# A change to a kernel

A Trainium2 kernel in Tile. Each change is traced through the code before it is run; then its result is given, and at the end why.

## The inputs

From the reference program:

~~~python
D_MODEL = 1024
BATCH = 1
SEQ = 1024
DEPTH = 1
SB_HEADS = 8
SB_HEAD_DIM = 64
SB_WIDTH = SB_HEADS * SB_HEAD_DIM
Q_BLOCK = 128
CONV_GROUPS = 8
CONV_GROUP_DIM = 64
CONV_WIDTH = CONV_GROUPS * CONV_GROUP_DIM
CONV_KSIZE = 3
N_BRANCHES = 2
N_GROUPS = 4
EXPERTS_PER_GROUP = 8
N_EXPERTS = N_GROUPS * EXPERTS_PER_GROUP
TOP_K_IN_GROUP = 2
D_EXPERT = 256
NORM_EPS = 1e-6
IN_SIZES = (SB_WIDTH, SB_WIDTH, SB_WIDTH, CONV_WIDTH, CONV_WIDTH, CONV_WIDTH, D_MODEL, D_MODEL)
IN_PROJ_WIDTH = sum(IN_SIZES)
IN_SPLITS = tuple(int(s) for s in np.cumsum(IN_SIZES)[:-1])
kernel_name = "hybrid_stickbreak_shortconv_hmoe"
_drawn_inputs = setup_inputs
def setup_inputs(seed: int = 0) -> dict:
    key = jax.random.key(seed)
    ks = jax.random.split(key, 20)
    f32 = jnp.float32
    nrm = lambda k, shape, fan_in: jax.random.normal(k, shape, f32) * (fan_in ** -0.5)
    gain = lambda k, shape: 1.0 + 0.05 * jax.random.normal(k, shape, f32)
    return {
        "x": jax.random.normal(ks[0], (BATCH, SEQ, D_MODEL), f32),
        "norm_mix_g": gain(ks[1], (DEPTH, D_MODEL)),
        "w_in": nrm(ks[2], (DEPTH, D_MODEL, IN_PROJ_WIDTH), D_MODEL),
        "q_norm_g": gain(ks[3], (DEPTH, SB_HEAD_DIM)),
        "k_norm_g": gain(ks[4], (DEPTH, SB_HEAD_DIM)),
        "conv_w": nrm(ks[5], (DEPTH, CONV_KSIZE, CONV_WIDTH), CONV_KSIZE),
        "w_sb_branch": nrm(ks[6], (DEPTH, SB_WIDTH, D_MODEL), SB_WIDTH),
        "w_conv_branch": nrm(ks[7], (DEPTH, CONV_WIDTH, D_MODEL), CONV_WIDTH),
        "w_out": nrm(ks[8], (DEPTH, D_MODEL, D_MODEL), D_MODEL),
        "norm_ffn_g": gain(ks[9], (DEPTH, D_MODEL)),
        "w_router_group": nrm(ks[10], (DEPTH, D_MODEL, N_GROUPS), D_MODEL),
        "b_router_group": 0.01 * jax.random.normal(ks[11], (DEPTH, N_GROUPS), f32),
        "w_router_expert": nrm(ks[12], (DEPTH, D_MODEL, N_EXPERTS), D_MODEL),
        "b_router_expert": 0.01 * jax.random.normal(ks[13], (DEPTH, N_EXPERTS), f32),
        "w_gate_e": nrm(ks[14], (DEPTH, N_EXPERTS, D_MODEL, D_EXPERT), D_MODEL),
        "w_up_e": nrm(ks[15], (DEPTH, N_EXPERTS, D_MODEL, D_EXPERT), D_MODEL),
        "w_down_e": nrm(ks[16], (DEPTH, N_EXPERTS, D_EXPERT, D_MODEL), D_EXPERT),
    }
def setup_inputs(seed=0):
    import zlib
    import numpy as np
    out = dict(_drawn_inputs(seed))
    spreads = {}
    factors = {'q_norm_g': 2.741, 'k_norm_g': 3.267, 'b_router_group': 4.12, 'b_router_expert': 3.675}
    for name, (base, spread) in spreads.items():
        noise = np.random.default_rng([zlib.crc32(name.encode()), seed]).standard_normal(out[name].shape)
        drawn = base * np.exp(spread * noise) if base else spread * noise
        out[name] = __import__('jax').numpy.asarray(drawn.astype(out[name].dtype))
    for name, factor in factors.items():
        out[name] = (out[name] * factor).astype(out[name].dtype)
    return out
~~~

## The kernel

This version passes the check below.

~~~python
from contextlib import ExitStack
import concourse.bass as bass
import concourse.tile as tile
from concourse import mybir
from concourse._compat import with_exitstack
import concourse._compat as _compat
def _warn_once_fixed(msg, *args, **kwargs):
    pass
_compat.warn_once_per_call_stack = _warn_once_fixed
_compat.log.warn_once_per_call_stack = _warn_once_fixed
try:
    bass.log.warn_once_per_call_stack = _warn_once_fixed
except Exception:
    pass
F32 = mybir.dt.float32
F32R = mybir.dt.float32r
BF16 = mybir.dt.bfloat16
I32 = mybir.dt.int32
AF = mybir.ActivationFunctionType
OP = mybir.AluOpType
AX = mybir.AxisListType
D = 1024
N = 1024
NH = 8
DH = 64
NE = 32
DE = 256
EPS = 1e-6
SLOTS = 96
NEG = -1.0e30
@with_exitstack
def tile_hybrid_block(
    ctx: ExitStack,
    tc: tile.TileContext,
    x, norm_mix_g, w_in, q_norm_g, k_norm_g, conv_w, w_sb_branch, w_conv_branch,
    w_out, norm_ffn_g, w_router_group, b_router_group, w_router_expert,
    b_router_expert, w_gate_e, w_up_e, w_down_e, out,
):
    nc = tc.nc
    V, S, G, T, Y = nc.vector, nc.scalar, nc.gpsimd, nc.tensor, nc.sync
    ctx.enter_context(tc.manual_schedule())
    def pool(name, side="left", bufs=1, space=None):
        kw = dict(space=space) if space is not None else dict(reuse_waits="tile")
        return tc.alloc_tile_pool(name=name, bufs=bufs, side=side, **kw)
    consts = pool("consts")
    psum = pool("psum", space=bass.MemoryType.PSUM)
    dram = pool("dram", space=bass.MemoryType.DRAM)
    PS = psum.tile([128, 8, 512], F32, name="PS")
    h2d = dram.tile([N, D], F32, name="h2d")
    x2 = x.rearrange("b n d -> (b n) d")
    win = w_in[0]
    def mm(o, a, b, start, stop):
        T.matmul(o, a, b, start=start, stop=stop)
    def mm3(o, aH, aL, bH, bL, start, stop):
        mm(o, aH, bH, start, False)
        mm(o, aH, bL, False, False)
        mm(o, aL, bH, False, stop)
    def bcast_row(ap, n):
        return bass.AP(tensor=ap.tensor, offset=ap.offset, ap=[[0, 128], [1, n]])
    wp = pool("wp")
    WH = wp.tile([128, 3072], F32R, name="WH")
    WL = wp.tile([128, 3072], F32R, name="WL")
    WH3 = WH.rearrange("p (k j c) -> p k j c", k=8, j=3)
    WL3 = WL.rearrange("p (k j c) -> p k j c", k=8, j=3)
    brp = pool("brp", bufs=2)
    vtp = pool("vtp")
    VT0 = vtp.tile([128, 8, 2, 128], F32R, name="vt0")
    hTp = pool("hT")
    hH = hTp.tile([128, 8, N], F32R, name="hH")
    hL = hTp.tile([128, 8, N], F32R, name="hL")
    xp = pool("xp", side="right")
    XT = [xp.tile([128, D], F32, name=f"x{t}") for t in range(8)]
    XN = [xp.tile([128, D], F32, name=f"xn{t}") for t in range(2)]
    xsq = xp.tile([128, D], F32, name="xsq")
    Y.dma_start(XT[0], x2[0:128, :])
    jp = consts.tile([128, 256], F32, name="jp")
    G.iota(jp, pattern=[[1, 256]], base=0, channel_multiplier=-1, allow_small_or_imprecise_dtypes=True)
    for t in range(1, 8):
        G.dma_start(XT[t], x2[t * 128:(t + 1) * 128, :])
    identF = consts.tile([128, 128], F32, name="identF")
    V.tensor_scalar(identF, jp[:, 0:128], 0.0, None, op0=OP.is_equal)
    identR = consts.tile([128, 128], F32R, name="identR")
    V.tensor_copy(identR, identF)
    identB = consts.tile([128, 128], BF16, name="identB")
    V.tensor_copy(identB, identF)
    maskB = consts.tile([128, 256], BF16, name="maskB")
    V.tensor_scalar(maskB, jp, 0.0, NEG, op0=OP.is_ge, op1=OP.mult)
    beforeB = consts.tile([128, 128], BF16, name="beforeB")
    V.tensor_scalar(beforeB, jp[:, 0:128], 0.0, None, op0=OP.is_gt)
    onesB = consts.tile([128, 128], BF16, name="onesB")
    V.memset(onesB, 1.0)
    rows = consts.tile([28, 128], F32, name="rows")
    Y.dma_start(rows[0:8], norm_mix_g[0].rearrange("(k p) -> k p", p=128))
    Y.dma_start(rows[8:20], conv_w[0].rearrange("j (b c) -> (j b) c", c=128))
    Y.dma_start(rows[20:28], norm_ffn_g[0].rearrange("(k p) -> k p", p=128))
    gq = consts.tile([128, 2, DH], F32, name="gq")
    Y.dma_start(gq[:, 0], bcast_row(q_norm_g, DH))
    Y.dma_start(gq[:, 1], bcast_row(k_norm_g, DH))
    cols = consts.tile([128, 28], F32, name="cols")
    T.transpose(PS[:, 7, 0:28], rows, identF[0:28, 0:28])
    V.tensor_copy(cols, PS[:, 7, 0:28])
    g1 = cols[:, 0:8]
    gqk = consts.tile([128, DH], F32, name="gqk")
    V.scalar_tensor_tensor(gqk, gq[:, 0], DH ** -0.5, gq[:, 1], op0=OP.mult, op1=OP.mult)
    def cw(j, b):
        return cols[:, 8 + 4 * j + b:9 + 4 * j + b]
    nrA = consts.tile([128, 16], F32, name="nrA")
    nrM = consts.tile([128, 16], F32, name="nrM")
    def rsqrt(y, ss, n, count, V=V):
        m, a = nrM[:, :n], nrA[:, :n]
        V.tensor_scalar(m, ss, 1.0 / count, EPS, op0=OP.mult, op1=OP.add)
        V.tensor_scalar(y.bitcast(I32), m.bitcast(I32), -0.5, float(0x5F3759DF), op0=OP.mult, op1=OP.add)
        for _ in range(3):
            V.tensor_mul(a, y, y)
            if V is G:
                V.tensor_mul(a, a, m)
                V.tensor_scalar(a, a, -0.5, 1.5, op0=OP.mult, op1=OP.add)
                V.tensor_mul(y, a, y)
            else:
                V.scalar_tensor_tensor(a, a, -0.5, m, op0=OP.mult, op1=OP.mult)
                V.scalar_tensor_tensor(y, a, 1.5, y, op0=OP.add, op1=OP.mult)
    WR = {}
    def w3_load(idx, kk):
        base, i = (0, idx) if idx < 4 else (1536, idx - 4)
        r = brp.tile([128, 1024], F32, name="br")
        v = r[:, 0:768].rearrange("p (k j c) -> p k j c", k=2, j=3)
        for a in range(2):
            k = 2 * kk + a
            src = win[k * 128:(k + 1) * 128, base:base + 1536].rearrange("p (j c) -> p j c", j=3)
            Y.dma_start(v[:, a], src[:, :, i * 128:(i + 1) * 128])
        WR[idx, kk] = v
    def w3_split(idx, k):
        r = WR[idx, k // 2][:, k % 2]
        S.activation(WH3[:, k], r, AF.Copy, scale=g1[:, k:k + 1])
        V.scalar_tensor_tensor(WL3[:, k], r, g1[:, k:k + 1], WH3[:, k], op0=OP.mult, op1=OP.subtract)
        if k in (1, 3):
            w3_load(idx, k // 2 + 2)
    xss = xp.tile([128, 8], F32, name="xss")
    xrs = xp.tile([128, 8], F32, name="xrs")
    def norm1a(t):
        S.activation(xsq, XT[t], AF.Square, accum_out=xss[:, t:t + 1])
        rsqrt(xrs[:, t:t + 1], xss[:, t:t + 1], 1, D)
        V.tensor_scalar(XN[t % 2], XT[t], xrs[:, t:t + 1], None, op0=OP.mult)
    def norm1b(t):
        xn = XN[t % 2]
        pb = PS[:, 2 * (t % 2):2 * (t % 2) + 2, :].rearrange("p b (k c) -> p (b k) c", c=128)
        for k in range(8):
            T.transpose(pb[:, k], xn[:, k * 128:(k + 1) * 128], identF)
        tsl = slice(t * 128, (t + 1) * 128)
        S.activation(hH[:, :, tsl], pb, AF.Copy)
        V.tensor_sub(hL[:, :, tsl], pb, hH[:, :, tsl])
    ep = pool("ep")
    raw = ep.tile([128, 8, 256], F32, name="raw")
    qsq = ep.tile([128, 2, 256], F32, name="qsq")
    qss = ep.tile([128, 8, 4], F32, name="qss")
    qrs = ep.tile([128, 8, 4], F32, name="qrs")
    SETS = [ep.tile([128, 3, N], F32R, name=f"set{i}") for i in range(2)]
    VT = [VT0, ep.tile([128, 8, 2, 128], F32R, name="vt1")]
    ST = [ep.tile([128, 2, 384], F32R, name=f"st{i}") for i in range(2)]
    def qkv_gen(p, banks):
        vt = VT[p % 2]
        for t in range(8):
            b = banks[t % len(banks)]
            o = PS[:, b, 0:384]
            tsl = slice(t * 128, (t + 1) * 128)
            for k in range(8):
                mm3(o, hH[:, k, tsl], hL[:, k, tsl], WH[:, k * 384:(k + 1) * 384],
                    WL[:, k * 384:(k + 1) * 384], k == 0, k == 7)
                if t == 6 and k < 2:
                    w3_load(p + 1, k)
                if t == 7:
                    w3_split(p + 1, k)
                yield 0.49
            S.activation(raw[:, t], o[:, 0:256], AF.Copy)
            S.activation(qsq[:, t % 2], o[:, 0:256], AF.Square)
            pv = o[:, 256:384].rearrange("p (h d) -> p h d", h=2)
            vf = vt[:, t].rearrange("p h d -> p (h d)")
            vh = bass.AP(tensor=vf.tensor, offset=vf.offset, ap=[vf.ap[0], [192, 2], [1, 64]])
            vl = bass.AP(tensor=vf.tensor, offset=vf.offset + 64, ap=[vf.ap[0], [64, 2], [1, 64]])
            S.activation(vh, pv, AF.Copy)
            V.tensor_sub(vl, pv, vh)
            V.tensor_reduce(qss[:, t], qsq[:, t % 2].rearrange("p (g d) -> p g d", d=64), axis=AX.X, op=OP.add)
            if t % 2 == 1:
                h2_ = slice(t - 1, t + 1)
                rs = qrs[:, h2_].rearrange("p t g -> p (t g)")
                rsqrt(rs, qss[:, h2_].rearrange("p t g -> p (t g)"), 8, DH, G)
                rv = raw[:, h2_].rearrange("p t (g d) -> p (t g) d", d=64)
                G.tensor_mul(rv, rv, rs[:, :, None].to_broadcast([128, 8, 64]))
                for a in range(2):
                    qv = raw[:, t - 1 + a, 0:128].rearrange("p (g d) -> p g d", d=64)
                    G.tensor_mul(qv, qv, gqk[:, None, :].to_broadcast([128, 2, 64]))
            yield 0.0
    def prep_stage(h, bt):
        c = 64 * (h % 2)
        t0 = 2 * bt
        st = ST[bt % 2]
        qn = raw[:, t0:t0 + 2, c:c + 64]
        S.activation(st[:, :, 0:64], qn, AF.Copy)
        V.tensor_sub(st[:, :, 64:128], qn, st[:, :, 0:64])
        kn = raw[:, t0:t0 + 2, 128 + c:192 + c][:, :, None, :].to_broadcast([128, 2, 2, 64])
        kh = st[:, :, 128:256].rearrange("p t (u d) -> p t u d", u=2)
        kl = st[:, :, 256:384].rearrange("p t (u d) -> p t u d", u=2)
        S.activation(kh, kn, AF.Copy)
        V.tensor_sub(kl, kn, kh)
    def prep_tr(h, bt, a):
        st = ST[bt % 2]
        pb = PS[:, 7, 0:384].rearrange("p (j c) -> p j c", j=3)
        for j in range(3):
            T.transpose(pb[:, j].bitcast(F32R), st[:, a, j * 128:(j + 1) * 128], identR)
        tsl = slice((2 * bt + a) * 128, (2 * bt + a + 1) * 128)
        S.activation(SETS[h % 2][:, :, tsl], pb, AF.Copy)
    prepped = {}
    def pair_fill(p, main):
        ev = {}
        def at(i, f, *a):
            ev.setdefault(i, []).append((f, a))
        def prep_at(h, bt, i0, i1, i2):
            at(i0, prep_stage, h, bt)
            at(i1, prep_tr, h, bt, 0)
            at(i2, prep_tr, h, bt, 1)
            at(i2, prepped.__setitem__, (h, bt), True)
        h = 2 * p + 1
        if h > 0:
            prep_at(h, 0, 0, 3, 6)
            prep_at(h, 1, 4, 9, 12)
            prep_at(h, 2, 10, 15, 18)
            prep_at(h, 3, 16, 21, 24)
        h += 1
        if h < NH:
            prep_at(h, 0, 54, 57, 60)
            prep_at(h, 1, 58, 62, 65)
            prep_at(h, 2, 63, 67, 70)
            prep_at(h, 3, 78, 81, 83)
        i = 0
        for c in main:
            for f, a in ev.pop(i, []):
                f(*a)
                c += 0.1
            yield c
            i += 1
        while ev:
            for f, a in ev.pop(i, []):
                f(*a)
            yield 0.5
            i += 1
    def conv_gen(banks):
        rf = raw.rearrange("p t c -> p (t c)")
        cc, cu = rf[:, 0:N], rf[:, N:2 * N]
        vf = VT0.rearrange("p t h d -> p (t h d)")
        nb = 0
        for j in (1, 2, 0):
            for half in range(2):
                hs = slice(half * 512, (half + 1) * 512)
                ps = PS[:, banks[nb % len(banks)], :]
                nb += 1
                for k in range(8):
                    mm3(ps, WH3[:, k, j, :], WL3[:, k, j, :], hH[:, k, hs], hL[:, k, hs], k == 0, k == 7)
                    yield 0.65
                if j == 1:
                    S.activation(cc[:, hs], ps, AF.Copy)
                elif j == 2:
                    V.tensor_mul(cu[:, hs], cc[:, hs], ps)
                else:
                    V.tensor_mul(cc[:, hs], cc[:, hs], ps)
                    S.activation(vf[:, hs], cc[:, hs], AF.Copy)
                    V.tensor_sub(vf[:, N + half * 512:N + (half + 1) * 512], cc[:, hs], vf[:, hs])
                yield 0.0
            if j == 2:
                conv_taps(V, cc, cu, 0)
    def conv_taps(E, y, cu, b):
        E.tensor_scalar(y, cu, cw(2, b), None, op0=OP.mult)
        E.scalar_tensor_tensor(y[:, 1:N], cu[:, 0:N - 1], cw(1, b), y[:, 1:N], op0=OP.mult, op1=OP.add)
        E.scalar_tensor_tensor(y[:, 2:N], cu[:, 0:N - 2], cw(0, b), y[:, 2:N], op0=OP.mult, op1=OP.add)
    class Fill:
        def __init__(self):
            self.q = []
            self.debt = 0.0
        def add(self, g):
            self.q.append(g)
        def run(self, cost):
            self.debt += cost
            while self.q and self.debt > 0:
                try:
                    self.debt -= next(self.q[0])
                except StopIteration:
                    self.q.pop(0)
            if not self.q:
                self.debt = 0.0
        def drain(self):
            while self.q:
                for _ in self.q[0]:
                    pass
                self.q.pop(0)
            self.debt = 0.0
        def until(self, cond):
            while self.q and not cond():
                self.run(max(0.01, 0.01 - self.debt))
    fill = Fill()
    def att_units(h):
        us = []
        for i in range(4):
            w = [256, 512, 256, 512][i]
            cm = 1 if i >= 2 else 0
            for c in range(cm, -1, -1):
                us.append((h, i, c, w if c == cm else 512, c == cm))
        return us
    state = {"sp": 0, "n": 0}
    def s1(n, u):
        h, i, c, w, diag = u
        st = SETS[h % 2]
        z = PS[:, 0:2, 0:w]
        for j in range(2):
            t = 2 * i + j
            zj = z[:, j]
            qs = st[:, 0, t * 128:(t + 1) * 128]
            for v in range(2):
                mm(zj, qs, st[:, 1 + v, 512 * c:512 * c + w], v == 0, v == 1 and not diag)
            if diag:
                if j == 0:
                    mm(zj[:, w - 256:w], identB, maskB, False, True)
                else:
                    mm(zj[:, w - 128:w], identB, maskB[:, 0:128], False, True)
        P, B = PT[n % 2], BT[n % 3]
        S.activation(P[:, :, 0:w], z, AF.Sigmoid, scale=-1.0)
        S.activation(B[:, :, 0:w], z, AF.Sigmoid)
    def s2_scan(n, u):
        h, i, c, w, diag = u
        P = PT[n % 2]
        if diag:
            V.memset(P[:, :, w:w + 1], 1.0)
        for j in range(2):
            pr = P[:, j, 0:w][:, ::-1]
            V.tensor_tensor_scan(pr, pr, pr, 1.0 if diag else P[:, j, w:w + 1], op0=OP.mult, op1=OP.bypass)
        if c:
            V.tensor_copy(PT[(n + 1) % 2][:, :, 512:513], P[:, :, 0:1])
    def s2_mul(n, u):
        w = u[3]
        P, B = PT[n % 2], BT[n % 3]
        V.tensor_mul(B[:, :, 0:w], B[:, :, 0:w], P[:, :, 1:w + 1])
    def s3(n, u, nxt, nxt2, budget):
        h, i, c, w, diag = u
        B = BT[n % 3]
        vt = VT[(h // 2) % 2]
        av = PS[:, 6, 0:256]
        hl = []
        for sp in range(w // 256):
            tr = 4 + state["sp"] % 2
            ahl = AHL[state["sp"] % 3]
            state["sp"] += 1
            for sj in range(2):
                for j in range(2):
                    T.transpose(PS[:, tr, (sj * 2 + j) * 128:(sj * 2 + j + 1) * 128],
                                B[:, j, (sp * 2 + sj) * 128:(sp * 2 + sj + 1) * 128], identF)
            S.activation(ahl[:, 0], PS[:, tr], AF.Copy)
            hl.append((tr, ahl))
        tr, ahl = hl[0]
        V.tensor_sub(ahl[:, 1], PS[:, tr], ahl[:, 0])
        fill.run(budget / 3)
        if nxt2:
            s1(n + 2, nxt2)
        if nxt:
            s2_scan(n + 1, nxt)
        for tr, ahl in hl[1:]:
            V.tensor_sub(ahl[:, 1], PS[:, tr], ahl[:, 0])
        if nxt:
            s2_mul(n + 1, nxt)
        fill.run(budget / 3)
        for sp, (tr, ahl) in enumerate(hl):
            for sj in range(2):
                s = 4 * c + 2 * sp + sj
                for v in range(2):
                    mm(av, vt[:, s, h % 2, :], ahl[:, v, sj * 256:(sj + 1) * 256],
                       diag and sp == 0 and sj == 0 and v == 0,
                       c == 0 and sp == w // 256 - 1 and sj == 1 and v == 1)
        if c == 0:
            m = slice(64 * (h % 2), 64 * (h % 2) + 64)
            o = slice(64 - 64 * (h % 2), 128 - 64 * (h % 2))
            S.activation(AVT[m], av[o], AF.Copy)
            V.tensor_add(attF[m, h // 2, i * 256:(i + 1) * 256], av[m], AVT[m])
        fill.run(budget / 3)
    norm1a(0)
    for k in range(2):
        w3_load(0, k)
    norm1b(0)
    for k in range(8):
        w3_split(0, k)
    norm1a(1)
    norm1b(1)
    norm1a(2)
    g0 = pair_fill(-1, qkv_gen(0, [4, 5, 6]))
    i = 0
    for t in range(8):
        if t + 3 < 8:
            norm1a(t + 3)
        for _ in range(9):
            next(g0, None)
        if t + 2 < 8:
            norm1b(t + 2)
    for _ in g0:
        pass
    xp.release()
    attp = pool("attF", side="right")
    attF = attp.tile([128, 4, N], F32, name="attF")
    ap = pool("ap")
    PT = [ap.tile([128, 2, 516], F32, name=f"pt{i}") for i in range(2)]
    BT = [ap.tile([128, 2, 512], F32, name=f"bt{i}") for i in range(3)]
    AHL = [ap.tile([128, 2, 512], F32R, name=f"ahl{i}") for i in range(3)]
    AVT = ap.tile([128, 256], F32, name="avt")
    UN = []
    for h in range(NH):
        UN += att_units(h)
    cost = {256: 0.55, 512: 1.0}
    per_pair = 2 * sum(cost[u[3]] for u in att_units(0))
    FILL = 50.0
    def unit(n):
        return UN[n] if n < len(UN) else None
    s1(0, UN[0])
    s1(1, UN[1])
    s2_scan(0, UN[0])
    s2_mul(0, UN[0])
    for n, u in enumerate(UN):
        h = u[0]
        if h % 2 == 0 and (n == 0 or UN[n - 1][0] != h):
            p = h // 2
            fill.add(pair_fill(p, qkv_gen(p + 1, [2, 3]) if p < 3 else conv_gen([2, 3])))
        nx2 = unit(n + 2)
        if nx2 and nx2[0] != UN[n + 1][0]:
            fill.until(lambda: all((nx2[0], bt) in prepped for bt in range(4)))
        s3(n, u, unit(n + 1), nx2, FILL * cost[u[3]] / per_pair)
    fill.drain()
    ap.release()
    ep.release()
    hTq = hTp
    hlp = pool("hlp")
    aH = hlp.tile([128, 4, N], F32R, name="aH")
    aL = hlp.tile([128, 4, N], F32R, name="aL")
    c3 = hlp.tile([128, 2, 3, N], F32R, name="c3")
    v0 = VT0.rearrange("p t h d -> p (t h d)")
    cH = [v0[:, 0:N]] + [c3[:, 0, b] for b in range(3)]
    cL = [v0[:, N:2 * N]] + [c3[:, 1, b] for b in range(3)]
    class Job:
        pass
    jobs = []
    def job(src, nk, gain, mH, mL, post):
        j = Job()
        j.src, j.nk, j.gain, j.mH, j.mL, j.post = src, nk, gain, mH, mL, post
        j.slot = len(jobs) % 3
        jobs.append(j)
    def job_load(j):
        nk = j.nk
        rt = brp.tile([128, 1024], F32, name="br")
        r = rt.rearrange("p (k c) -> p k c", c=128)
        Y.dma_start(r[:, 0:nk], j.src.rearrange("(k p) c -> p k c", p=128))
        j.wH = WH[:, j.slot * 1024:(j.slot + 1) * 1024].rearrange("p (k c) -> p k c", c=128)
        j.wL = WL[:, j.slot * 1024:(j.slot + 1) * 1024].rearrange("p (k c) -> p k c", c=128)
        if j.gain:
            for k in range(nk):
                S.activation(j.wH[:, k], r[:, k], AF.Copy, scale=g1[:, k:k + 1])
                V.scalar_tensor_tensor(j.wL[:, k], r[:, k], g1[:, k:k + 1], j.wH[:, k],
                                       op0=OP.mult, op1=OP.subtract)
        else:
            S.activation(j.wH[:, 0:nk], r[:, 0:nk], AF.Copy)
            V.tensor_sub(j.wL[:, 0:nk], r[:, 0:nk], j.wH[:, 0:nk])
    def job_mm(j, pair):
        for k in range(j.nk):
            seq = ((j.wH, j.mH), (j.wH, j.mL), (j.wL, j.mH))
            for q, (w, m) in enumerate(seq):
                for half in range(2):
                    mm(PS[:, 2 * pair + half, :], w[:, k], m[k][:, half * 512:(half + 1) * 512],
                       k == 0 and q == 0, k == j.nk - 1 and q == 2)
        j.post(PS[:, 2 * pair:2 * pair + 2, :].rearrange("p b c -> p (b c)"))
    hHk = [hH[:, k] for k in range(8)]
    hLk = [hL[:, k] for k in range(8)]
    aHk = [aH[:, k] for k in range(4)]
    aLk = [aL[:, k] for k in range(4)]
    cp = pool("cp", bufs=2)
    cst = {}
    def conv_jobs(b):
        def post_c(ps):
            cst["cc"] = cp.tile([128, N], F32, name="cc")
            S.activation(cst["cc"], ps, AF.Copy)
        def post_u(ps):
            cu = cp.tile([128, N], F32, name="cu")
            V.tensor_mul(cu, cst["cc"], ps)
            conv_taps(V, cst["cc"], cu, b)
        def post_b(ps):
            y = cst["cc"]
            V.tensor_mul(y, y, ps)
            S.activation(cH[b], y, AF.Copy)
            V.tensor_sub(cL[b], y, cH[b])
        for base, post in ((2048, post_c), (2560, post_u), (1536, post_b)):
            c0 = base + b * 128
            job(win[:, c0:c0 + 128], 8, True, hHk, hLk, post)
    mst = {}
    def merge_jobs(b):
        blk = slice(b * 128, (b + 1) * 128)
        def post_gb(ps):
            mst["b"] = mst["mp"].tile([128, N], F32, name="sgb")
            S.activation(mst["b"], ps, AF.Sigmoid)
        def post_bb(ps):
            V.tensor_mul(mst["b"], mst["b"], ps)
        def post_ga(ps):
            mst["a"] = mst["mp"].tile([128, N], F32, name="sga")
            S.activation(mst["a"], ps, AF.Sigmoid)
        def post_ba(ps):
            V.tensor_mul(mst["a"], mst["a"], ps)
            (G if b < 7 else V).tensor_add(mst["mg"][:, :, b, :], mst["a"].rearrange("p (t c) -> p t c", c=128),
                                         mst["b"].rearrange("p (t c) -> p t c", c=128))
        js = [(win[:, 4096 + b * 128:4096 + (b + 1) * 128], 8, True, hHk, hLk, post_gb),
              (w_conv_branch[0][:, blk], 4, False, cH, cL, post_bb),
              (win[:, 3072 + b * 128:3072 + (b + 1) * 128], 8, True, hHk, hLk, post_ga),
              (w_sb_branch[0][:, blk], 4, False, aHk, aLk, post_ba)]
        for q in (0, 1, 2, 3) if b < 7 else (0, 2, 1, 3):
            job(*js[q])
    for b in range(1, 4):
        conv_jobs(b)
    for b in range(8):
        merge_jobs(b)
    job_load(jobs[0])
    job_load(jobs[1])
    for p in range(4):
        S.activation(aH[:, p], attF[:, p], AF.Copy)
        V.tensor_sub(aL[:, p], attF[:, p], aH[:, p])
    attp.release()
    OW = {}
    hHf = hH.rearrange("p k n -> p (k n)")
    hLf = hL.rearrange("p k n -> p (k n)")
    MHL = [hLf[:, i * 2048:(i + 1) * 2048].rearrange("p (v b c) -> p v b c", v=2, b=8) for i in (1, 2)]
    MHL.append(VT0.rearrange("p t h d -> p (t h d)").rearrange("p (v b c) -> p v b c", v=2, b=8))
    def out_w(k):
        r = brp.tile([128, 1024], F32, name="br")
        Y.dma_start(r, w_out[0][k * 128:(k + 1) * 128, :])
        if k < 3:
            sl = slice(1024 * ((len(jobs) + k) % 3), 1024 * ((len(jobs) + k) % 3) + 1024)
            OW[k] = (WH[:, sl], WL[:, sl])
        else:
            v = hHf[:, (k - 3) * 2048:(k - 2) * 2048] if k < 7 else hLf[:, 0:2048]
            OW[k] = (v[:, 0:1024], v[:, 1024:2048])
        S.activation(OW[k][0], r, AF.Copy)
        V.tensor_sub(OW[k][1], r, OW[k][0])
    def merged_hl(t, b0=0, b1=8):
        m = MHL[t % 3]
        S.activation(m[:, 0, b0:b1], MG[:, t, b0:b1], AF.Copy)
        V.tensor_sub(m[:, 1, b0:b1], MG[:, t, b0:b1], m[:, 0, b0:b1])
    NCJ = 9
    for n, j in enumerate(jobs):
        if n == NCJ:
            cp.release()
            mgp = pool("mgp", side="right")
            MG = mgp.tile([128, 8, 8, 128], F32, name="mg")
            mst["mg"] = MG
            mst["mp"] = pool("mp", side="right")
        if n + 2 < len(jobs):
            job_load(jobs[n + 2])
        elif n == len(jobs) - 2:
            out_w(0)
            merged_hl(0, 0, 7)
            out_w(3)
            merged_hl(1, 0, 7)
            out_w(4)
        else:
            out_w(1)
            out_w(5)
            out_w(6)
        job_mm(j, n % 4)
    OUT_K = (0, 3, 4, 1, 5, 6, 2, 7)
    merged_hl(0, 7, 8)
    merged_hl(1, 7, 8)
    out_w(2)
    out_w(7)
    mst["mp"].release()
    hlp.release()
    rc = pool("rc", side="right")
    OHA = rc.tile([128, NE], F32, name="oha")
    OHB = rc.tile([128, NE], BF16, name="ohb")
    RK = rc.tile([128, 16], F32, name="rk")
    GE = rc.tile([128, 16], F32, name="ge")
    iot = rc.tile([128, 128], F32, name="iot")
    G.iota(iot, pattern=[[1, 128]], base=0, channel_multiplier=0, allow_small_or_imprecise_dtypes=True)
    iog = rc.tile([128, 4, 8], F32, name="iog")
    G.iota(iog, pattern=[[1, 4], [0, 8]], base=0, channel_multiplier=0, allow_small_or_imprecise_dtypes=True)
    tok = rc.tile([128, 8], F32, name="tok")
    G.iota(tok, pattern=[[128, 8]], base=1, channel_multiplier=1, allow_small_or_imprecise_dtypes=True)
    dumpc = rc.tile([128, 1], F32, name="dumpc")
    G.iota(dumpc, pattern=[[0, 1]], base=N + 1, channel_multiplier=1, allow_small_or_imprecise_dtypes=True)
    idx = rc.tile([128, NE], I32, name="idx")
    slw = rc.tile([128, 2, NE], F32, name="slw")
    wsl, rsl = slw[:, 0], slw[:, 1]
    TW = rc.tile([128, 16, 3], F32, name="TW")
    incl = rc.tile([128, NE], F32, name="incl")
    nxi = rc.tile([1, 1], I32, name="nxi")
    V.memset(OHA, 0.0)
    chunks = []
    for e in range(NE):
        chunks += [(e, i) for i in range(4)]
        if e >= 1:
            chunks += [(e - 1, 4), (e - 1, 5)]
    chunks += [(NE - 1, 4), (NE - 1, 5)]
    CH = []
    lst = {"n": 0}
    def load_chunk(r, i, wg, wu, wd, Y=Y):
        if i < 4:
            v = r.rearrange("p (k j c) -> p k j c", k=2, j=2)
            for j, w in enumerate((wg, wu)):
                Y.dma_start(v[:, :, j], w[i * 256:(i + 1) * 256].rearrange("(k p) c -> p k c", p=128))
        else:
            Y.dma_start(r, wd[(i - 4) * 128:(i - 3) * 128])
    def load_upto(n, ring=0, Y=Y):
        while lst["n"] < min(n, len(chunks)):
            e, i = chunks[lst["n"]]
            load_chunk(CH[lst["n"] % (ring or len(chunks))], i, w_gate_e[0, e], w_up_e[0, e], w_down_e[0, e], Y)
            lst["n"] += 1
    NCA, NCB, NPRE = 6, 16, 8
    NC = NCA + 10 + NCB
    cha = pool("cha", side="right")
    CH += [cha.tile([128, 1024], F32, name=f"cha{i}") for i in range(NCA)]
    op = pool("op", side="right")
    XR = [op.tile([128, D], F32, name=f"xr{i}") for i in range(4)]
    HX = [op.tile([128, D], F32, name=f"hx{i}") for i in range(2)]
    X1T = op.tile([128, 8, 128], F32, name="x1t")
    g2 = op.tile([128, D], F32, name="g2")
    sqj = op.tile([128, D], BF16, name="sqj")
    n2s = op.tile([128, 16], F32, name="n2s")
    n2r = op.tile([128, 8], F32, name="n2r")
    wr = op.tile([128, 8, 36], F32, name="wrt")
    rb = op.tile([128, 36], F32, name="rb")
    LG = [op.tile([128, 40], F32, name=f"lg{i}") for i in range(2)]
    def load_x(t):
        Y.dma_start(XR[t % 4], x2[t * 128:(t + 1) * 128, :])
    load_x(0)
    load_x(1)
    Y.dma_start(wr[:, :, 0:32], w_router_expert[0].rearrange("(k p) c -> p k c", p=128))
    Y.dma_start(wr[:, :, 32:36], w_router_group[0].rearrange("(k p) c -> p k c", p=128))
    Y.dma_start(g2, bcast_row(norm_ffn_g, D))
    Y.dma_start(rb[:, 0:32], bcast_row(b_router_expert, 32))
    Y.dma_start(rb[:, 32:36], bcast_row(b_router_group, 4))
    G.tensor_mul(wr, wr, cols[:, 20:28][:, :, None].to_broadcast([128, 8, 36]))
    zrow = X1T.rearrange("p k c -> p (k c)")
    G.memset(zrow, 0.0)
    Y.dma_start(out[N:N + 128, :], zrow)
    for i in range(2):
        G.memset(LG[i][:, 36:40], -3.0e38)
    load_x(2)
    load_upto(NCA)
    def out_mm(t, k, halves=(0, 1)):
        m, (wh, wl) = MHL[t % 3], OW[k]
        for half in halves:
            hs = slice(half * 512, (half + 1) * 512)
            mm3(PS[:, 2 * (t % 2) + half, :], m[:, 0, k], m[:, 1, k], wh[:, hs], wl[:, hs],
                k == OUT_K[0], k == OUT_K[-1])
    sm = pool("sm", side="right", bufs=2)
    RNK = PS[:, 6, 64:96]
    TAB = PS[0:SLOTS, 7, 0:3 * NE]
    pb = PS[:, 4:6, :].rearrange("p b (k c) -> p (b k) c", c=128)
    st = {}
    def add_x(t, half):
        hs = slice(half * 512, (half + 1) * 512)
        xr = XR[t % 4][:, hs]
        V.tensor_add(xr, xr, PS[:, 2 * (t % 2) + half, :])
        S.activation(sqj[:, hs], xr, AF.Square, accum_out=n2s[:, 2 * t + half:2 * t + half + 1])
    def put_x(t, half):
        tsl, hs = slice(t * 128, (t + 1) * 128), slice(half * 512, (half + 1) * 512)
        G.tensor_mul(HX[t % 2][:, hs], XR[t % 4][:, hs], g2[:, hs])
        Y.dma_start(h2d[tsl, hs], HX[t % 2][:, hs])
        Y.dma_start(out[tsl, hs], XR[t % 4][:, hs])
    def norm2(t, E):
        ss = n2s[:, 2 * t:2 * t + 1]
        E.tensor_add(ss, ss, n2s[:, 2 * t + 1:2 * t + 2])
        rsqrt(n2r[:, t:t + 1], ss, 1, D, E)
    def tr_x(t, half):
        xr = XR[t % 4]
        for k in range(4 * half, 4 * half + 4):
            T.transpose(pb[:, k], xr[:, k * 128:(k + 1) * 128], identF)
        S.activation(X1T[:, 4 * half:4 * half + 4], pb[:, 4 * half:4 * half + 4], AF.Copy)
    def route(t):
        lp = PS[:, 6, 0:36]
        for k in range(8):
            mm(lp, X1T[:, k], wr[:, k], k == 0, k == 7)
        lg = LG[t % 2]
        rs = n2r[:, t:t + 1]
        V.scalar_tensor_tensor(lg[:, 0:36], lp, rs, rb, op0=OP.mult, op1=OP.add)
        m8 = sm.tile([128, 2, 8], F32, name="m8")
        i8 = sm.tile([128, 2, 8], mybir.dt.uint32, name="i8")
        s = sm.tile([128, 12], F32, name="s")
        pen = sm.tile([128, NE], F32, name="pen")
        OH = sm.tile([128, 2, NE], F32, name="OH")
        ohs = sm.tile([128, NE], BF16, name="ohs")
        tw = sm.tile([128, 2, 3, NE], F32, name="tw")
        V.max(m8[:, 0], lg[:, 32:40])
        V.max_index(i8[:, 0], m8[:, 0], lg[:, 32:40])
        V.tensor_copy(s[:, 0:1], i8[:, 0, 0:1])
        V.tensor_scalar(pen, iog.rearrange("p g e -> p (g e)"), s[:, 0:1], NEG, op0=OP.not_equal, op1=OP.mult)
        V.tensor_add(pen, pen, lg[:, 0:NE])
        V.max(m8[:, 1], pen)
        V.max_index(i8[:, 1], m8[:, 1], pen)
        ge = GE[:, 2 * t:2 * t + 2]
        V.tensor_copy(ge, i8[:, 1, 0:2])
        V.tensor_tensor(OH, iot[:, None, 0:NE].to_broadcast([128, 2, NE]),
                        ge[:, :, None].to_broadcast([128, 2, NE]), op=OP.is_equal)
        V.tensor_add(ohs, OH[:, 0], OH[:, 1])
        st[t] = OH, ohs, tw
        G.tensor_scalar(s[:, 1:2], m8[:, 0, 0:1], -1.0, None, op0=OP.mult)
        S.activation(s[:, 2:6], lg[:, 32:36], AF.Exp, bias=s[:, 1:2], accum_out=s[:, 6:7])
        G.tensor_sub(s[:, 7:8], m8[:, 1, 1:2], m8[:, 1, 0:1])
        S.activation(s[:, 8:9], s[:, 7:8], AF.Exp)
        G.tensor_scalar(s[:, 9:10], s[:, 8:9], 1.0, None, op0=OP.add)
        G.tensor_mul(s[:, 9:10], s[:, 9:10], s[:, 6:7])
        V.reciprocal(s[:, 9:10], s[:, 9:10])
        tv = TW[:, 2 * t:2 * t + 2]
        G.tensor_mul(tv[:, 0, 1:2], s[:, 9:10], rs)
        G.tensor_mul(tv[:, 1, 1:2], tv[:, 0, 1:2], s[:, 8:9])
        G.tensor_copy(tv[:, :, 2:3], rs[:, :, None].to_broadcast([128, 2, 1]))
        G.tensor_copy(tv[:, :, 0:1], tok[:, t:t + 1, None].to_broadcast([128, 2, 1]))
        for c in range(2):
            G.tensor_mul(tw[:, c], OH[:, c, None, :].to_broadcast([128, 3, NE]),
                         tv[:, c, :, None].to_broadcast([128, 3, NE]))
    def rank(t):
        OH, ohs, tw = st[t]
        if t == 0:
            mm(RNK, beforeB, ohs, True, True)
        else:
            mm(RNK, beforeB, ohs, True, False)
            mm(RNK, onesB, OHB, False, True)
        R = sm.tile([128, 2, SLOTS], F32, name="R")
        pr = sm.tile([128, 2, NE], F32, name="pr")
        V.tensor_mul(pr, OH, RNK[:, None, :].to_broadcast([128, 2, NE]))
        rk = RK[:, 2 * t:2 * t + 2]
        V.tensor_reduce(rk, pr, axis=AX.X, op=OP.add)
        V.tensor_tensor(R, iot[:, None, 0:SLOTS].to_broadcast([128, 2, SLOTS]),
                        rk[:, :, None].to_broadcast([128, 2, SLOTS]), op=OP.is_equal)
        G.tensor_add(OHA, OHA, ohs)
        G.tensor_copy(OHB, OHA)
        st[t] = R, tw
    def table(t):
        R, tw = st.pop(t)
        for c in range(2):
            i = 2 * t + c
            mm(TAB, R[:, c], tw[:, c].rearrange("p a e -> p (a e)"), i == 0, i == 15)
    for k in OUT_K:
        for t in range(2):
            out_mm(t, k)
    CH += [brp.tile([128, 1024], F32, name="br") for _ in range(2)]
    merged_hl(2)
    CH += [MG[:, t].rearrange("p b c -> p (b c)") for t in range(8)]
    load_upto(NCA + 5)
    def sched(t, n):
        for f, a in EV.get((t, n), ()):
            f(*a)
    EV = {}
    def at(t, n, f, *a):
        EV.setdefault((t, n), []).append((f, a))
    def tr2(t):
        tr_x(t, 0)
        tr_x(t, 1)
    for t in range(7):
        if t < 2:
            at(2, 2 + 3 * t, tr2, t)
            at(2, 4 + 3 * t, route, t)
            at(3, 1 + 2 * t, rank, t)
            at(3, 2 + 2 * t, table, t)
        elif t < 6:
            at(t + 1, 4, tr2, t)
            at(t + 1, 6, route, t)
            at(t + 2, 1, rank, t)
            at(t + 2, 3, table, t)
        else:
            at(7, 3, tr2, 6)
            at(7, 4, route, 6)
            at(7, 6, rank, 6)
            at(7, 7, table, 6)
    def finish(t):
        for half in range(2):
            add_x(t, half)
        norm2(t, G)
        for half in range(2):
            put_x(t, half)
    finish(0)
    finish(1)
    load_x(3)
    merged_hl(3)
    at(2, 3, load_x, 4)
    for t in range(2, 7):
        for n, k in enumerate(OUT_K):
            out_mm(t, k)
            sched(t, n)
        finish(t)
        if t + 2 < 8:
            merged_hl(t + 2)
            load_upto(NCA + 5 + t - 1)
        if t + 3 < 8:
            load_x(t + 3)
    t = 7
    for half in range(2):
        for n, k in enumerate(OUT_K):
            out_mm(t, k, (half,))
            if n % 2:
                sched(t, 4 * half + n // 2)
            if half and n == 1:
                tr_x(7, 0)
        add_x(7, half)
        put_x(7, half)
    tr_x(7, 1)
    norm2(7, V)
    route(7)
    rank(7)
    table(7)
    t2 = sm.tile([128, NE], F32, name="t2")
    V.tensor_scalar(t2[0:SLOTS], TAB[:, 0:NE], 0.0, dumpc[0:SLOTS], op0=OP.is_equal, op1=OP.mult)
    V.scalar_tensor_tensor(idx[0:SLOTS], TAB[:, 0:NE], -1.0, t2[0:SLOTS], op0=OP.add, op1=OP.add)
    S.activation(slw[0:SLOTS].rearrange("p a e -> p (a e)"), TAB[:, NE:3 * NE], AF.Copy)
    ext = rc.tile([128, NE], F32, name="ext")
    cnt = rc.tile([128, NE], F32, name="cnt")
    def count_slots():
        mm(RNK, onesB, OHB, True, True)
        V.tensor_copy(cnt, RNK)
        V.memset(ext, 0.0)
        for r in range(1, (N - 1) // SLOTS + 1):
            V.scalar_tensor_tensor(ext, cnt, float(SLOTS * r), ext, op0=OP.is_gt, op1=OP.add)
        V.tensor_tensor_scan(incl, ext, ext, 0.0, op0=OP.add, op1=OP.bypass)
        V.tensor_copy(nxi, incl[0:1, NE - 1:NE])
    sm.release()
    op.release()
    hTp.release()
    me = pool("me")
    XE = [me.tile([SLOTS, D], F32, name=f"xe{i}") for i in range(3)]
    XET = [me.tile([128, 2, 8, SLOTS], F32R, name=f"xet{i}") for i in range(2)]
    YE = [me.tile([SLOTS, D], F32, name=f"ye{i}") for i in range(2)]
    SG = [me.tile([SLOTS, DE], F32, name=f"sg{i}") for i in range(2)]
    AC = [me.tile([SLOTS, DE], F32, name=f"ac{i}") for i in range(2)]
    ACT_ = [me.tile([128, 2, 2, SLOTS], F32R, name=f"act{i}") for i in range(2)]
    HW = [(WH[:, i * 1024:(i + 1) * 1024], WL[:, i * 1024:(i + 1) * 1024]) for i in range(3)]
    HW.append((v0[:, 0:1024], v0[:, 1024:2048]))
    chb = pool("chb")
    CH += [chb.tile([128, 1024], F32, name=f"chb{i}") for i in range(NCB)]
    for i in range(3):
        G.memset(XE[i], 0.0)
    load_upto(NCA + 10 + NPRE, NC)
    def gather(e):
        G.indirect_dma_start(out=XE[e % 3][:, :], out_offset=None, in_=h2d[:, :],
                             in_offset=bass.IndirectOffsetOnAxis(ap=idx[0:SLOTS, e:e + 1], axis=0),
                             bounds_check=N - 1, oob_is_err=False)
    split = {}
    cst2 = {"n": 0, "h": 0}
    def split_chunk(r, key):
        wh, wl = HW[cst2["h"] % len(HW)]
        cst2["h"] += 1
        S.activation(wh, r, AF.Copy)
        V.tensor_sub(wl, r, wh)
        split[key] = (wh, wl)
    def split_upto(n):
        while cst2["n"] < min(n, len(chunks)):
            e, i = chunks[cst2["n"]]
            split_chunk(CH[cst2["n"] % NC], (e, i))
            cst2["n"] += 1
            if cst2["n"] > 3:
                load_upto(cst2["n"] + NC, NC)
    def expert_mm(e, i, xt, at, o):
        wh, wl = split.pop((e, i))
        if i < 4:
            for kk in range(2):
                k = 2 * i + kk
                cs = slice(kk * 512, (kk + 1) * 512)
                mm3(o, xt[:, 0, k], xt[:, 1, k], wh[:, cs], wl[:, cs], k == 0, k == 7)
        else:
            k = i - 4
            for half in range(2):
                hs = slice(half * 512, (half + 1) * 512)
                mm3(PS[0:SLOTS, 2 + half, :], at[:, 0, k], at[:, 1, k], wh[:, hs], wl[:, hs], k == 0, k == 1)
    def xT(e):
        xe = XE[e % 3]
        xt = XET[e % 2]
        for half in range(2):
            pb = PS[:, 4 + half, 0:4 * SLOTS].rearrange("p (k c) -> p k c", c=SLOTS)
            for k in range(4):
                kk = half * 4 + k
                T.transpose(pb[:, k], xe[:, kk * 128:(kk + 1) * 128], identF[0:SLOTS, 0:SLOTS])
            S.activation(xt[:, 0, half * 4:half * 4 + 4], pb, AF.Copy)
            V.tensor_sub(xt[:, 1, half * 4:half * 4 + 4], pb, xt[:, 0, half * 4:half * 4 + 4])
    pos = {"n": 0}
    def gateup(e):
        xt = XET[e % 2]
        o = PS[0:SLOTS, e % 2, :]
        for i in range(4):
            expert_mm(e, i, xt, None, o)
            pos["n"] += 1
            split_upto(pos["n"] + 3)
        sg, ac = SG[e % 2], AC[e % 2]
        S.activation(sg, o[:, 0:DE], AF.Silu, scale=rsl[0:SLOTS, e:e + 1])
        V.scalar_tensor_tensor(ac, o[:, DE:2 * DE], wsl[0:SLOTS, e:e + 1], sg, op0=OP.mult, op1=OP.mult)
    def aT(e):
        ac, at = AC[e % 2], ACT_[e % 2]
        pb = PS[:, 6, 0:2 * SLOTS].rearrange("p (k c) -> p k c", c=SLOTS)
        for k in range(2):
            T.transpose(pb[:, k], ac[:, k * 128:(k + 1) * 128], identF[0:SLOTS, 0:SLOTS])
        S.activation(at[:, 0], pb, AF.Copy)
        V.tensor_sub(at[:, 1], pb, at[:, 0])
    def down(e):
        at, ye = ACT_[e % 2], YE[e % 2]
        for k in range(2):
            expert_mm(e, 4 + k, None, at, None)
            pos["n"] += 1
            split_upto(pos["n"] + 3)
        S.activation(ye, PS[0:SLOTS, 2:4, :].rearrange("p b c -> p (b c)"), AF.Copy)
        G.indirect_dma_start(out=out[:, :], out_offset=bass.IndirectOffsetOnAxis(ap=idx[0:SLOTS, e:e + 1], axis=0),
                             in_=ye[:, :], in_offset=None, compute_op=OP.add)
    gather(0)
    gather(1)
    count_slots()
    split_upto(3)
    xT(0)
    load_upto(NC + 3, NC, S)
    for e in range(NE):
        if e + 2 < NE:
            gather(e + 2)
        gateup(e)
        if e + 1 < NE:
            xT(e + 1)
        if e >= 1:
            down(e - 1)
        aT(e)
    down(NE - 1)
    chb.release()
    lp = pool("lp")
    ROT = [lp.tile([128, SLOTS], F32, name=f"ro{i}") for i in range(2)]
    cj = lp.tile([128, 1], F32, name="cj")
    le = lp.tile([128, 2, NE], F32, name="le")
    es = lp.tile([128, 4], F32, name="es")
    ei = lp.tile([1, 1], I32, name="ei")
    rr = lp.tile([128, 2, 16], F32, name="rr")
    ix = lp.tile([128, 1], I32, name="ix")
    wx = lp.tile([128, 5], F32, name="wx")
    V.memset(cj, -1.0)
    _, (nx,) = nc.values_load_multi_w_load_instructions(nxi[0:1, 0:1], min_val=0, max_val=2 * N // SLOTS)
    with tc.For_i(0, nx, 1):
        V.tensor_scalar(cj, cj, 1.0, None, op0=OP.add)
        V.tensor_scalar(le[:, 0], incl, cj, None, op0=OP.is_le)
        V.tensor_reduce(es[:, 0:1], le[:, 0], axis=AX.X, op=OP.add)
        V.tensor_mul(le[:, 1], le[:, 0], incl)
        V.tensor_reduce(es[:, 1:2], le[:, 1], axis=AX.X, op=OP.max)
        V.tensor_sub(es[:, 2:3], cj, es[:, 1:2])
        V.tensor_scalar(es[:, 2:3], es[:, 2:3], 1.0, float(SLOTS), op0=OP.add, op1=OP.mult)
        V.tensor_copy(ei, es[0:1, 0:1])
        V.tensor_scalar(rr[:, 0], GE, es[:, 0:1], None, op0=OP.is_equal)
        V.tensor_scalar(rr[:, 1], RK, es[:, 2:3], 1.0, op0=OP.subtract, op1=OP.add)
        V.tensor_mul(rr[:, 1], rr[:, 1], rr[:, 0])
        for i in range(16):
            ro = ROT[i % 2]
            V.tensor_scalar(ro, iot[:, 1:SLOTS + 1], rr[:, 1, i:i + 1], None, op0=OP.is_equal)
            mm(PS[0:SLOTS, 7, 0:3], ro, TW[:, i], i == 0, i == 15)
        V.tensor_copy(wx[0:SLOTS, 0:3], PS[0:SLOTS, 7, 0:3])
        V.tensor_scalar(wx[0:SLOTS, 3:4], wx[0:SLOTS, 0:1], 0.0, dumpc[0:SLOTS], op0=OP.is_equal, op1=OP.mult)
        V.scalar_tensor_tensor(ix[0:SLOTS], wx[0:SLOTS, 0:1], -1.0, wx[0:SLOTS, 3:4], op0=OP.add, op1=OP.add)
        ev = Y.value_load(ei[0:1, 0:1], min_val=0, max_val=NE - 1)
        for i in range(6):
            load_chunk(CH[i], i, *[w[0][bass.ds(ev, 1)].rearrange("o k c -> (o k) c")
                                   for w in (w_gate_e, w_up_e, w_down_e)])
        G.indirect_dma_start(out=XE[0][:, :], out_offset=None, in_=h2d[:, :],
                             in_offset=bass.IndirectOffsetOnAxis(ap=ix[0:SLOTS, 0:1], axis=0),
                             bounds_check=N - 1, oob_is_err=False)
        xT(0)
        for i in range(6):
            split_chunk(CH[i], (-1, i))
            expert_mm(-1, i, XET[0], ACT_[0], PS[0:SLOTS, 0, :])
            if i == 3:
                sg, ac = SG[0], AC[0]
                S.activation(sg, PS[0:SLOTS, 0, 0:DE], AF.Silu, scale=wx[0:SLOTS, 2:3])
                V.scalar_tensor_tensor(ac, PS[0:SLOTS, 0, DE:2 * DE], wx[0:SLOTS, 1:2], sg, op0=OP.mult, op1=OP.mult)
                aT(0)
        S.activation(YE[0], PS[0:SLOTS, 2:4, :].rearrange("p b c -> p (b c)"), AF.Copy)
        G.indirect_dma_start(out=out[:, :], out_offset=bass.IndirectOffsetOnAxis(ap=ix[0:SLOTS, 0:1], axis=0),
                             in_=YE[0][:, :], in_offset=None, compute_op=OP.add)
    lp.release()
    for q in (me, cha, rc, mgp, vtp, brp, wp, consts, dram, psum):
        q.release()
_INS = ['x', 'norm_mix_g', 'w_in', 'q_norm_g', 'k_norm_g', 'conv_w', 'w_sb_branch', 'w_conv_branch',
        'w_out', 'norm_ffn_g', 'w_router_group', 'b_router_group', 'w_router_expert', 'b_router_expert',
        'w_gate_e', 'w_up_e', 'w_down_e']
def kernel(**inputs):
    import numpy as _np
    import concourse.bacc as _bacc
    import concourse.tile as _tile
    from concourse import mybir as _mybir
    from concourse.bass_utils import run_bass_kernel_spmd as _run
    nc = _bacc.Bacc("TRN2", target_bir_lowering=False, num_devices=1)
    arrays, args = {}, []
    for name in _INS:
        a = _np.ascontiguousarray(inputs[name])
        arrays[f"in_{name}_dram"] = a
        args.append(nc.dram_tensor(f"in_{name}_dram", a.shape, _mybir.dt.from_np(a.dtype), kind="ExternalInput").ap())
    args.append(nc.dram_tensor("out_0_dram", (N + 128, D), _mybir.dt.float32, kind="ExternalOutput").ap())
    with _tile.TileContext(nc) as tc:
        tile_hybrid_block(tc, *args)
    r = _run(nc, [arrays], core_ids=[0])
    return r.results[0]["out_0_dram"][:N].reshape(1, N, D)
~~~

## The check

Each version is built for the chip and then run in the instruction-level simulator with its race detector on. The run must end, and the outputs must be finite and agree with the reference within bounds. A version can fail by a data race, a semaphore race, a deadlock, NaN or inf, wrong values, a read of memory that it has not written, or a refusal by the build. The simulator fills memory that was never written with NaN and refuses most reads of bytes that still belong to an earlier tile. Tile gives a tile its slot at its first write; tiles of one tag take their slots in the order in which the code first writes them, while other ready work may be reordered; a deadlock over slots is found when the kernel is built.

## Change 1, to the kernel above

~~~diff
--- before.py
+++ after.py
@@ -492,30 +492,36 @@
             c0 = base + b * 128
             job(win[:, c0:c0 + 128], 8, True, hHk, hLk, post)
     mst = {}
+    mjobs = []
     def merge_jobs(b):
         blk = slice(b * 128, (b + 1) * 128)
         def post_gb(ps):
-            mst["b"] = mst["mp"].tile([128, N], F32, name="sgb")
-            S.activation(mst["b"], ps, AF.Sigmoid)
+            S.activation(mst["mg"][:, :, b, :], ps.rearrange("p (t c) -> p t c", c=128), AF.Sigmoid)
         def post_bb(ps):
-            V.tensor_mul(mst["b"], mst["b"], ps)
+            mg = mst["mg"][:, :, b, :]
+            V.tensor_mul(mg, mg, ps.rearrange("p (t c) -> p t c", c=128))
         def post_ga(ps):
-            mst["a"] = mst["mp"].tile([128, N], F32, name="sga")
-            S.activation(mst["a"], ps, AF.Sigmoid)
+            mst[b] = mst["mp"].tile([128, N], F32, name="sga")
+            S.activation(mst[b], ps, AF.Sigmoid)
         def post_ba(ps):
-            V.tensor_mul(mst["a"], mst["a"], ps)
-            (G if b < 7 else V).tensor_add(mst["mg"][:, :, b, :], mst["a"].rearrange("p (t c) -> p t c", c=128),
-                                         mst["b"].rearrange("p (t c) -> p t c", c=128))
+            V.tensor_mul(mst[b], mst[b], ps)
+            mg = mst["mg"][:, :, b, :]
+            (G if b < 7 else V).tensor_add(mg, mg, mst[b].rearrange("p (t c) -> p t c", c=128))
         js = [(win[:, 4096 + b * 128:4096 + (b + 1) * 128], 8, True, hHk, hLk, post_gb),
               (w_conv_branch[0][:, blk], 4, False, cH, cL, post_bb),
               (win[:, 3072 + b * 128:3072 + (b + 1) * 128], 8, True, hHk, hLk, post_ga),
               (w_sb_branch[0][:, blk], 4, False, aHk, aLk, post_ba)]
-        for q in (0, 1, 2, 3) if b < 7 else (0, 2, 1, 3):
-            job(*js[q])
+        mjobs.append(js)
     for b in range(1, 4):
         conv_jobs(b)
     for b in range(8):
         merge_jobs(b)
+    for js in mjobs[:6]:
+        for q in js:
+            job(*q)
+    for q in (0, 2, 1, 3):
+        for b in (6, 7):
+            job(*mjobs[b][q])
     job_load(jobs[0])
     job_load(jobs[1])
     for p in range(4):
@@ -549,25 +555,30 @@
             mgp = pool("mgp", side="right")
             MG = mgp.tile([128, 8, 8, 128], F32, name="mg")
             mst["mg"] = MG
-            mst["mp"] = pool("mp", side="right")
-        if n + 2 < len(jobs):
+            mst["mp"] = pool("mp", side="right", bufs=2)
+        left = len(jobs) - n
+        if left > 2:
             job_load(jobs[n + 2])
-        elif n == len(jobs) - 2:
-            out_w(0)
-            merged_hl(0, 0, 7)
+        if left == 4:
             out_w(3)
-            merged_hl(1, 0, 7)
             out_w(4)
-        else:
-            out_w(1)
+        elif left == 3:
             out_w(5)
             out_w(6)
+        elif left == 2:
+            out_w(7)
+            for t in range(2):
+                merged_hl(t, 0, 6)
+            out_w(0)
+        elif left == 1:
+            for t in range(2):
+                merged_hl(t, 6, 7)
+            out_w(1)
         job_mm(j, n % 4)
-    OUT_K = (0, 3, 4, 1, 5, 6, 2, 7)
-    merged_hl(0, 7, 8)
-    merged_hl(1, 7, 8)
+    OUT_K = (3, 4, 5, 6, 0, 1, 2, 7)
+    for t in range(2):
+        merged_hl(t, 7, 8)
     out_w(2)
-    out_w(7)
     mst["mp"].release()
     hlp.release()
     rc = pool("rc", side="right")
~~~

### Trace

1. Hunks.
- Hunk 1: `post_gb` and `post_bb` now write and scale `MG[:, :, b, :]` in place. The `sgb` tile goes away. `sga` is kept per block as `mst[b]`. Blocks 0 to 5 keep their order; blocks 6 and 7 are interleaved in order q = 0, 2, 1, 3.
- Hunk 2: pool `mp` gets `bufs=2`. The `out_w` and `merged_hl` calls move to `left` = 4, 3, 2, 1. `OUT_K` is reordered. Touched: `hH`, `hL` (aliased by `OW[3..7]`, `MHL[0]`, `MHL[1]`), `VT0`, `WH`/`WL` slots, tag `br`, PSUM pairs `n % 4`.

2. Job list. There are 9 conv jobs (n = 0..8) and 32 merge jobs, so `len(jobs)` = 41. Blocks 0 to 5 take n = 9..32. The tail:
- 33 gb6, 34 gb7, 35 ga6, 36 ga7, 37 bb6, 38 bb7, 39 ba6, 40 ba7.
- `left` = 41 − n: 4 at n=37, 3 at 38, 2 at 39, 1 at 40.
- Slots `n % 3`: 37→1, 38→2, 39→0, 40→1.
- `job_load(jobs[n + 2])` runs for `left > 2`, so n ≤ 38 loads up to job 40. Every job is loaded once.

3. Weight slots. At n=37, `job_load(39)` writes slot 0, last read by job 36, traced in the previous trip. At n=38, `job_load(40)` writes slot 1, last read by job 37, already traced. At the first trips, n=0 loads job 2 into slot 2 while jobs 0 and 1 hold slots 0 and 1. Each overwrite follows its last reader in trace order, and Tile draws the WAR edge from the access history.

4. `out_w` for k < 3 uses slot `(41 + k) % 3`: k=0→2, k=1→0, k=2→1.
- `out_w(0)` at n=39 writes slot 2. Its reader job 38 is traced; job 39 uses slot 0, job 40 slot 1. No live weight is hit.
- `out_w(1)` at n=40 writes slot 0, after `job_mm` of job 39. Job 40 reads slot 1.
- `out_w(2)` after the loop writes slot 1, after job 40.
All three land on dead slots.

5. Do `out_w(3..7)` overwrite `hH`/`hL` while a job still needs them? The readers are the jobs with `hHk, hLk`: conv jobs, gb and ga. The last is ga7 at n=36, whose `job_mm` is traced in trip 36.
- `out_w(3)`, `out_w(4)` at n=37 write `hHf[:, 0:2048]` and `hHf[:, 2048:4096]`.
- `out_w(5)`, `out_w(6)` at n=38 write `4096:6144` and `6144:8192`; `hHf` has 8·1024 = 8192 columns, so the end is in bounds.
- `out_w(7)` at n=39 writes `hLf[:, 0:2048]`.
Jobs 37 to 40 read `cH/cL` and `aHk/aLk` only. The order `for q in (0, 2, 1, 3): for b in (6, 7)` puts both ga jobs ahead of n=37, which closes this.

6. `merged_hl(t, b0, b1)` writes `MHL[t % 3]`: `hLf[:, 2048:4096]` for t=0 and `hLf[:, 4096:6144]` for t=1, disjoint from `OW[7]`. It reads `MG[:, t, b0:b1]`. Are those blocks final?
- n=39, before `job_mm`: blocks 0..5. Block 5's `post_ba` ran at n=32. Final.
- n=40, before `job_mm`: block 6. `post_ba` of block 6 ran inside `job_mm` at n=39. Final.
- After the loop: block 7, finished at n=40.
Blocks 0..7 are covered once each for t = 0, 1. `MHL[2]` is `VT0`, which holds `cH[0]`/`cL[0]`; `merged_hl(2)` comes after bb7 (n=38).

7. Values in `MG`. For block b: `post_gb` writes sigmoid(gb), `post_bb` multiplies by the conv branch, `post_ba` adds `mst[b]` = sigmoid(ga)·attention branch. The order gb, bb, ba holds per block: 33, 37, 39 for b=6 and 34, 38, 40 for b=7. The first writer of every `MG[:, :, b, :]` is the activation in `post_gb`, and `MG` is allocated at `n == NCJ` = 9, before `job_mm` of job 9 calls it. The closures read `mst["mg"]` at call time. The sum matches the old a + b in fp32. `ps` rearranged as `p (t c) -> p t c` maps token t·128+c to `MG[:, t, b, c]`, the same mapping the old add used.

8. Legality of the new operands.
- `ps` is `PS[:, 2*pair:2*pair+2, :]` merged to 1024 contiguous columns; the split to [128, 8, 128] has steps 128 and 1 within the partition.
- ScalarE reads PSUM and writes SBUF with step 1024 elements on t, which fits the 16-bit step field that the Trainium skill's SBUF — State Buffer page limits below 32768.
- `V.tensor_mul(mg, mg, ps...)` has one PSUM input; the Trainium skill's PSUM — Partial Sum Buffer page allows one tensor input from PSUM. Output and first input are the identical pattern.
- `G.tensor_add(mg, mg, mst[b]...)` touches SBUF only, all from partition 0, each core on its own partitions.

9. Slots of tag `sga`, two buffers. Tiles are first written in order b = 0..7. `sga6` (n=35) and `sga7` (n=36) are live together until n=39 and n=40. `sga6` needs the slot of `sga4`, released after its add at n=28; `sga7` needs that of `sga5`, released after its add at n=32. Both releases depend only on earlier-traced work. Two live tiles in two slots give no cycle. Space: old `sgb` + `sga` = 2 × 4 KiB, new 2 × `sga` = 8 KiB. Unchanged.

10. Tag `br`, two buffers. Sequence at the tail: load 39, w3, w4, load 40, w5, w6, w7, w0, w1, w2. Each tile is read only by the ScalarE copy and VectorE subtraction traced directly after its DMA, so the third tile waits on work traced before it. The copy for `out_w(3)` waits on job 36's matmuls, which need nothing traced later. No wait points forward in trace order.

11. PSUM. `job_mm(j, n % 4)` rotates pairs 0..3; job n+4 reuses the pair after the `post` of job n, which is the only reader. Each half opens with `k == 0 and q == 0` as start. Jobs 37..40 use pairs 1, 2, 3, 0.

12. `OUT_K = (3, 4, 5, 6, 0, 1, 2, 7)` holds each of 0..7 once. Start is `k == OUT_K[0]` (3) and stop is `k == OUT_K[-1]` (7), for both loops and the per-half loop at t=7. `OW[k]` exists for all eight keys before the first `out_mm`: 3, 4, 5, 6, 7, 0, 1 in the loop, 2 after it. The `sched(t, n)` events key on position, not on k. Only the summation order shifts.

13. Removed block: the `sgb` tile and its release. The data waits it carried are replaced by RAW edges on `MG`; the slot wait on its release goes with the tile. Writes to different b are strided and disjoint; a coarser tracker could only add waits on earlier instructions.

14. Weighing. No fault was found. The riskiest new access is `out_w(3)` and `out_w(4)` overwriting `hH` at `left == 4`; it is closed by `for q in (0, 2, 1, 3): for b in (6, 7)`, which places the last `hH` reader at n=36. Next is the pair of live `sga` tiles, closed by `bufs=2`. The forecast is a pass.

Verdict before the run: it passes the check (chance of passing: 90 in 100).

### Result

The version passed the check.

## Why change 1 passed

A near version deadlocked:

~~~text
DeadlockException: Deadlock detected!
Tile br_5740 (needed by I-5741, InstDMACopy from kernel.py::453) is waiting for a slot of tag 'br' (without tag= or offset=, a tile's tag is its name) of pool 'brp' (bufs=2); all of that tag's slots are held by br_5632, br_5686.
Tile sgb_5630 (needed by I-5631, InstActivation from kernel.py::500) is waiting for a slot of tag 'sgb' (without tag= or offset=, a tile's tag is its name) of pool 'mp' (bufs=1); all of that tag's slots are held by sgb_5562.
If the tiles on a line above must be live at the same time, raise bufs= for their tag or give some of them another tag.
  line 997, in kernel: with _tile.TileContext(nc) as tc:
~~~

From that version to this one:

~~~diff
--- before.py
+++ after.py
@@ -497,15 +497,15 @@
         blk = slice(b * 128, (b + 1) * 128)
         def post_gb(ps):
-            mst["b", b] = mst["mp"].tile([128, N], F32, name="sgb")
-            S.activation(mst["b", b], ps, AF.Sigmoid)
+            S.activation(mst["mg"][:, :, b, :], ps.rearrange("p (t c) -> p t c", c=128), AF.Sigmoid)
         def post_bb(ps):
-            V.tensor_mul(mst["b", b], mst["b", b], ps)
+            mg = mst["mg"][:, :, b, :]
+            V.tensor_mul(mg, mg, ps.rearrange("p (t c) -> p t c", c=128))
         def post_ga(ps):
-            mst["a", b] = mst["mp"].tile([128, N], F32, name="sga")
-            S.activation(mst["a", b], ps, AF.Sigmoid)
+            mst[b] = mst["mp"].tile([128, N], F32, name="sga")
+            S.activation(mst[b], ps, AF.Sigmoid)
         def post_ba(ps):
-            V.tensor_mul(mst["a", b], mst["a", b], ps)
-            (G if b < 7 else V).tensor_add(mst["mg"][:, :, b, :], mst["a", b].rearrange("p (t c) -> p t c", c=128),
-                                         mst["b", b].rearrange("p (t c) -> p t c", c=128))
+            V.tensor_mul(mst[b], mst[b], ps)
+            mg = mst["mg"][:, :, b, :]
+            (G if b < 7 else V).tensor_add(mg, mg, mst[b].rearrange("p (t c) -> p t c", c=128))
         js = [(win[:, 4096 + b * 128:4096 + (b + 1) * 128], 8, True, hHk, hLk, post_gb),
               (w_conv_branch[0][:, blk], 4, False, cH, cL, post_bb),
@@ -556,23 +556,28 @@
             MG = mgp.tile([128, 8, 8, 128], F32, name="mg")
             mst["mg"] = MG
-            mst["mp"] = pool("mp", side="right")
-        if n + 2 < len(jobs):
+            mst["mp"] = pool("mp", side="right", bufs=2)
+        left = len(jobs) - n
+        if left > 2:
             job_load(jobs[n + 2])
-        elif n == len(jobs) - 2:
-            out_w(0)
-            merged_hl(0, 0, 7)
+        if left == 4:
             out_w(3)
-            merged_hl(1, 0, 7)
             out_w(4)
-        else:
-            out_w(1)
+        elif left == 3:
             out_w(5)
             out_w(6)
+        elif left == 2:
+            out_w(7)
+            for t in range(2):
+                merged_hl(t, 0, 6)
+            out_w(0)
+        elif left == 1:
+            for t in range(2):
+                merged_hl(t, 6, 7)
+            out_w(1)
         job_mm(j, n % 4)
-    OUT_K = (0, 3, 4, 1, 5, 6, 2, 7)
-    merged_hl(0, 7, 8)
-    merged_hl(1, 7, 8)
+    OUT_K = (3, 4, 5, 6, 0, 1, 2, 7)
+    for t in range(2):
+        merged_hl(t, 7, 8)
     out_w(2)
-    out_w(7)
     mst["mp"].release()
     hlp.release()
~~~

The tightest place was the tail order `for q in (0, 2, 1, 3): for b in (6, 7)`, which makes the gate results of blocks 6 and 7 live together. The jobs run gb6 (n=33), gb7 (34), ga6 (35), ga7 (36), bb6, bb7, ba6 (39), ba7 (40).

The deciding rule is in the message: tiles that must be live at the same time need that many slots of their tag. In the near version `post_gb` took a tile named `sgb` from `pool("mp", side="right")` with `bufs=1`. Block 7's tile was needed at n=34, while block 6's is freed only by the add in `post_ba` at n=39. The message shows `sgb_5630` waiting on `sgb_5562`, likely blocks 7 and 6. The `br` line is likely a consequence: the ScalarE copies in `job_load` that free a `br` slot stand behind the blocked activation. The original kernel lived with `bufs=1` because each block finished before the next began.

Two lines keep this version right. `S.activation(mst["mg"][:, :, b, :], ..., AF.Sigmoid)` writes into `MG`, so the tag `sgb` is gone. `pool("mp", side="right", bufs=2)` gives `sga` two slots: block 6's tile (n=35 to 39) and block 7's (n=36 to 40) take the slots freed at n=28 and n=32. `sga` with one slot would likely form the same cycle (not run).

On a chip. No chip run of this version is shown, and a pass in the simulator leaves that open.

The trace in hindsight. The forecast was right. Steps 13 and 9 decided it: `sgb`, the tag the message names, is removed, and the two live `sga` tiles have two slots, freed by the adds at n=28 and n=32. Step 14 ranked the overwrite of `hH` at `left == 4` first; the near version's message shows the slot count in pool `mp` as the risk that a run met. Step 5 closes the `hH` risk correctly, the last reader being n=36. The pass settles, for the build and the simulator, the acceptance of the strided `MG[:, :, b, :]` operands in step 8. It does not show how finely the builder tracks `MG` (step 13), only that its waits formed no cycle.

To carry over. When jobs of different blocks are interleaved, list for each pool tag the job that first writes each tile and the job that last reads it, and check that the number of tiles live at once does not exceed `bufs`.
